# A change to a kernel

A Trainium2 kernel in Tile for eight cores. Each change is traced through the code before it is run; then its result is given, and at the end why.

## The inputs

From the reference program:

~~~python
D_MODEL = 1024
BATCH = 1
SEQ = 256
DEPTH = 2
HEAD_DIM = 64
N_MIX_HEADS = 12
SWA_KV_HEADS = 3
SWA_WINDOW = 128
DIL_GROUPS = ((128, 1), (512, 4), (2048, 16))
DIL_HEADS = 4
MAX_DIL = 16
N_MEM = 256
MEM_HEADS = 4
BLOCK = 128
N_BUCKETS = 32
MAX_DISTANCE = 2048
D_FF = 3584
N_EXPERTS = 8
TOP_K = 2
EPS = 1e-5
NEG = -1e30
SWA_IN = N_MIX_HEADS * HEAD_DIM + 2 * SWA_KV_HEADS * HEAD_DIM + MEM_HEADS * HEAD_DIM
DIL_IN = len(DIL_GROUPS) * 3 * DIL_HEADS * HEAD_DIM + MEM_HEADS * HEAD_DIM
SWA_CAT = N_MIX_HEADS * HEAD_DIM + MEM_HEADS * HEAD_DIM
DIL_CAT = DIL_HEADS * HEAD_DIM + MEM_HEADS * HEAD_DIM
kernel_name = "hybrid_swa_sink_dilated_moe_trunk"
_drawn_inputs = setup_float32
def setup_float32(seed: int = 0) -> dict:
    key = jax.random.key(0)
    ks = iter(jax.random.split(key, 32))
    f32 = jnp.float32
    n_even, n_odd = (DEPTH + 1) // 2, DEPTH // 2
    def nrm(shape, scale):
        return jax.random.normal(next(ks), shape, f32) * scale
    def gain(shape):
        return 1.0 + nrm(shape, 0.02)
    d = D_MODEL
    return {
        "x": nrm((BATCH, SEQ, d), 1.0),
        "mem": nrm((BATCH, N_MEM, d), 1.0),
        "rel_bias_table": nrm((N_BUCKETS, N_MIX_HEADS), 0.2),
        "mem_norm": gain((d,)),
        "norm_mix": gain((DEPTH, d)),
        "norm_ffn": gain((DEPTH, d)),
        "final_norm": gain((d,)),
        "swa_w_in": nrm((n_even, d, SWA_IN), d ** -0.5),
        "swa_sinks": nrm((n_even, N_MIX_HEADS), 0.5),
        "swa_w_mem_kv": nrm((n_even, d, 2 * MEM_HEADS * HEAD_DIM), d ** -0.5),
        "swa_w_out": nrm((n_even, SWA_CAT, d), SWA_CAT ** -0.5),
        "dil_w_in": nrm((n_odd, d, DIL_IN), d ** -0.5),
        "dil_w_mem_kv": nrm((n_odd, d, 2 * MEM_HEADS * HEAD_DIM), d ** -0.5),
        "dil_w_out": nrm((n_odd, DIL_CAT, d), DIL_CAT ** -0.5),
        "ffn_gate": nrm((n_even, d, D_FF), d ** -0.5),
        "ffn_up": nrm((n_even, d, D_FF), d ** -0.5),
        "ffn_down": nrm((n_even, D_FF, d), D_FF ** -0.5),
        "router": nrm((n_odd, d, N_EXPERTS), d ** -0.5),
        "moe_gate": nrm((n_odd, N_EXPERTS, d, D_FF), d ** -0.5),
        "moe_up": nrm((n_odd, N_EXPERTS, d, D_FF), d ** -0.5),
        "moe_down": nrm((n_odd, N_EXPERTS, D_FF, d), D_FF ** -0.5),
    }
def setup_float32(seed=0):
    import zlib
    import numpy as np
    out = dict(_drawn_inputs(seed))
    spreads = {}
    factors = {'mem_norm': 6.672,
     'norm_mix': 5.164,
     'final_norm': 7.513,
     'swa_sinks': 6.37,
     'norm_ffn': 3.579}
    for name, (base, spread) in spreads.items():
        noise = np.random.default_rng([zlib.crc32(name.encode()), seed]).standard_normal(out[name].shape)
        drawn = base * np.exp(spread * noise) if base else spread * noise
        out[name] = __import__('jax').numpy.asarray(drawn.astype(out[name].dtype))
    for name, factor in factors.items():
        out[name] = (out[name] * factor).astype(out[name].dtype)
    return out
def setup_inputs():
    return {k: jnp.asarray(v).astype(jnp.bfloat16) for k, v in setup_float32(0).items()}
~~~

## The kernel

This version passes the check below. Parts that the changes do not touch are left out, as marked.

~~~python
import math
import numpy as np
import concourse.bass as bass
import concourse.tile as tile
from concourse import mybir
BF = mybir.dt.bfloat16
H = mybir.dt.float16
F32 = mybir.dt.float32
I32 = mybir.dt.int32
ACT = mybir.ActivationFunctionType
ALU = mybir.AluOpType
AX = mybir.AxisListType
NEG = -1e30
EPS = 1e-5
D = 1024
S = 256
FF = 3584
C8 = ("core_a", "core_b", "hbm")
def input_shard_spec():
    return {
        "swa_w_out": (None, None, C8),
        "dil_w_out": (None, None, C8),
        "ffn_gate": (None, None, C8),
        "ffn_up": (None, None, C8),
        "ffn_down": (None, C8, None),
        "moe_gate": (None, C8, None, None),
        "moe_up": (None, C8, None, None),
        "moe_down": (None, C8, None, None),
    }
def t5_bucket_np(d):
    d = np.maximum(np.asarray(d), 0)
    ratio = np.maximum(d, 1).astype(np.float32) / np.float32(16)
    large = 16 + (np.log(ratio) / np.float32(math.log(2048 / 16)) * np.float32(16)).astype(np.int32)
    return np.where(d < 16, d, np.minimum(large, 31))
# ... lines 35 to 51 left out
def kernel(tc: tile.TileContext, ins: dict, outs: list) -> None:
    import ml_dtypes
    nc = tc.nc
    G = [list(range(8))]
    bf16 = ml_dtypes.bfloat16
    A = {k: v for k, v in ins.items()}
# ... lines 58 to 65 left out
    for i in range(6):
        mlhs[max(0, i - 2), i] = NEG
    mlhs_d = nc.inline_tensor(mlhs.astype(bf16), name="c_mlhs")
    oh_d = nc.inline_tensor(bias_onehots().astype(bf16), name="c_oh")
# ... lines 70 to 77 left out
    with ExitStack() as es:
        pers = es.enter_context(tc.sbuf_pool(name="pers", bufs=1))
        wk = es.enter_context(tc.sbuf_pool(name="wk", bufs=1))
        big = es.enter_context(tc.sbuf_pool(name="big", bufs=1))
        early = es.enter_context(tc.sbuf_pool(name="early", bufs=1))
        pp = es.enter_context(tc.psum_pool(name="pp", bufs=7))
        pres = es.enter_context(tc.psum_pool(name="pres", bufs=1))
        def T(pool, shape, dt=BF, name=None, **k):
            return pool.tile(shape, dt, name=name, **k)
        def kload(dst, src, eng=None):
            (eng or nc.sync).dma_start(out=dst, in_=src)
        def sload(dst, src):
            for i in range(2):
                kload(dst[:, 4 * i : 4 * i + 4], src[:, 4 * i : 4 * i + 4])
        es.enter_context(tc.manual_schedule())
        xm = T(big, [128, 4, D], name="xm", tag="S0")
        def tload(i, src):
            for t in range(2):
                kload(xm[:, i + t], src.rearrange("(t p) d -> p t d", p=128)[:, t])
# ... lines 97 to 113 left out
        def fill(n):
            ps = pp.tile([128, 256], F32, name="fill", tag="pp")
            for _ in range(n):
                nc.tensor.matmul(ps[:], zero[:, 0:128], zero[:, 0:256], start=True, stop=True, skip_group_check=True)
        scr = T(pers, [128, 2], F32, name="scr")
        nc.vector.tensor_copy(scr[:, 0:1], zero[:, bass.ds(dv_b * 128, 1)])
        wps = pp.tile([128, 256], F32, name="fill", tag="pp")
        nc.tensor.matmul(wps[:], zero[:, bass.ds(pe_b * 128, 128)], zero[:, 0:256], start=True, stop=True, skip_group_check=True)
        fill(8)
        w_in0 = A["swa_w_in"][0].rearrange("(k p) c -> p k c", p=128)
        w_in1 = A["dil_w_in"][0].rearrange("(k p) c -> p k c", p=128)
        wm0 = A["swa_w_mem_kv"][0].rearrange("(k p) c -> p k c", p=128)
        wm1 = A["dil_w_mem_kv"][0].rearrange("(k p) c -> p k c", p=128)
        S3 = T(big, [128, 8, 8, 64], name="S3", tag="S3")
        Wq0 = S3[:, :, 0:4, :]
        Wkm = S3[:, :, 4:8, :]
        Wkv0 = T(big, [128, 8, 8, 64], name="Wkv0", tag="S4")
        Wk0, Wv0, Wvm = Wkv0[:, :, 0:3, :], Wkv0[:, :, 3:6, :], Wkv0[:, :, 6:8, :]
        for i in range(4):
            ks = slice(2 * i, 2 * i + 2)
            kload(Wkv0[:, ks, 0:6, :].rearrange("p k g e -> p k (g e)"), w_in0[:, ks, 768:1152])
        mlhs = T(early, [4, 6], name="mlhs")
        kload(mlhs[:], mlhs_d[:, :])
        tload(2, mem)
        for g in range(3):
            kload(Wq0[:, :, g, :], w_in0[:, :, bass.ds(sp_p * 64 + g * 256, 64)])
        kload(Wq0[:, :, 3, :], w_in0[:, :, bass.ds(sp_p * 64 + 1152, 64)])
        kload(Wkm[:, :, 1, :], wm0[:, :, bass.ds(sp_p * 64, 64)])
        kload(Wvm[:, :, 0, :], wm0[:, :, bass.ds(sp_p * 64 + 256, 64)])
        sload(Wkm[:, :, 3, :], wm1[:, :, bass.ds(sp_p * 64, 64)])
        sload(Wvm[:, :, 1, :], wm1[:, :, bass.ds(sp_p * 64 + 256, 64)])
        S9 = T(big, [128, 4096], name="S9", tag="S9")
        Wv1 = S9[:, 0:1536].rearrange("p (k g e) -> p k g e", k=8, g=3)
        Wo0 = S9[:, 1536:2560].rearrange("p (j q c) -> p j q c", j=2, q=4)
        Wo1 = S9[:, 2560:3072].rearrange("p (q c) -> p q c", q=4)
        wo0v = A["swa_w_out"][0].rearrange("(u q e) c -> u e q c", u=4, q=4)
        for u in range(4):
            kload(Wo0[(u % 2) * 64 : (u % 2) * 64 + 64, u // 2, :, :], wo0v[u])
        Wg = T(big, [128, 8, 448], name="Wg", tag="S5")
        Wu = T(big, [128, 8, 448], name="Wu", tag="S6")
        fg = A["ffn_gate"][0].rearrange("(k p) f -> p k f", p=128)
        fu = A["ffn_up"][0].rearrange("(k p) f -> p k f", p=128)
        for k in range(8):
            kload(Wg[:, k], fg[:, k])
        for k in range(8):
            kload(Wu[:, k], fu[:, k])
        Wd = T(big, [112, 4, D], name="Wd", tag="S7")
        wdv = A["ffn_down"][0].rearrange("(m j) d -> m j d", j=4)
        for j in range(4):
            for h in range(2):
                kload(Wd[:, j, h * 512 : h * 512 + 512], wdv[:, j, h * 512 : h * 512 + 512])
        Wqk1 = T(big, [128, 8, 7, 64], name="Wqk1", tag="S8")
        Wq1, Wk1 = Wqk1[:, :, 0:4, :], Wqk1[:, :, 4:7, :]
        for g in range(3):
            sload(Wk1[:, :, g, :], w_in1[:, :, bass.ds(sp_p * 64 + g * 768 + 256, 64)])
        for g in range(3):
            sload(Wq1[:, :, g, :], w_in1[:, :, bass.ds(sp_p * 64 + g * 768, 64)])
        sload(Wq1[:, :, 3, :], w_in1[:, :, bass.ds(sp_p * 64 + 2304, 64)])
        for g in range(3):
            sload(Wv1[:, :, g, :], w_in1[:, :, bass.ds(sp_p * 64 + g * 768 + 512, 64)])
        for u in range(2):
            kload(Wo1[u * 64 : u * 64 + 64, :, :], A["dil_w_out"][0, u * 256 : (u + 1) * 256, :].rearrange("(q e) c -> e q c", q=4))
        mg = A["moe_gate"][0, 0].rearrange("(k p) f -> p k f", p=128)
        mu = A["moe_up"][0, 0].rearrange("(k p) f -> p k f", p=128)
        md = A["moe_down"][0, 0].rearrange("(k p) d -> p k d", p=128)
        MG, MU, MD = [], [], []
        tags = ["S%d" % i for i in (10, 11, 12, 13, 14, 15, 16, 17, 0, 1, 2, 3, 4, 5, 6, 7, 8, 9, 10, 11, 12)]
        def load_chunk(n):
            if n < 14:
                lst, src, nm, i = (MG, mg, "MG", n // 2) if n % 2 == 0 else (MU, mu, "MU", n // 2)
                t_ = T(big, [128, 8, 512], name="%s%d" % (nm, i), tag=tags[n])
                for k in range(8):
                    kload(t_[:, k], src[:, k, i * 512 : i * 512 + 512])
            else:
                i = n - 14
                lst = MD
                t_ = T(big, [128, 16, 256], name="MD%d" % i, tag=tags[n])
                for b in range(0, 16, 2):
                    q, k = divmod(16 * i + b, 28)
                    kload(t_[:, b : b + 2], md[:, k : k + 2, q * 256 : q * 256 + 256])
            lst.append(t_)
        for n in range(8):
            load_chunk(n)
        tabT = T(early, [128, 6], name="tabT")
        nc.gpsimd.memset(tabT[:], 0.0)
        mhalf = T(pers, [128, 2], F32, name="mhalf")
        nc.gpsimd.memset(mhalf[:], -0.5)
        kT, qT, Vp = {}, {}, {}
        vm = T(early, [128, 2, 2, 64], H, name="vm")
        for l in range(2):
            dt = F32 if l == 0 else H
            kT[l] = T(early, [128, 2, 256], dt, name="kT%d" % l, tag="kT%d" % l)
            qT[l] = T(early, [128, 4, 128], dt, name="qT%d" % l, tag="qT%d" % l)
        sinkb = T(early, [128, 4], name="sinkb")
        nc.gpsimd.memset(sinkb[:], NEG)
        biasT = T(early, [128, 2, 4, 256], name="biasT")
        evZ = T(wk, [128, 8, 132], F32, name="evZ")
        evA = evZ[:, :, 0:128].bitcast(H)
        evB = evZ[:, :, 0:128].bitcast(BF)
        evP = T(wk, [128, 8, 128], F32, name="evP")
        evO = evP[:].bitcast(H)
        evS = [T(wk, [128, 8, 2], F32, name="evS%d" % i) for i in range(2)]
        evS3 = T(wk, [128, 8, 18], F32, name="evS3")
        shared = [evZ, evP, *evS, evS3]
        cc = es.enter_context(tc.collective(replica_groups=G, shared_outs=[t[:] for t in shared], sems=11))
        semi = iter(cc.sems)
        def bcast(dst, src, pat, rearr=False):
            s = next(semi)
            kw = {"rearrange": pat} if rearr else {"repeat": pat}
            inc = cc.remote_dma_broadcast_einops(dst, src, remote_sem=s, **kw)
            return lambda: cc.wait_inc(s, inc, acquire=[dst])
        oh = T(early, [128, 512], name="oh", tag="acts")
        kload(oh[:], oh_d[0:128, bass.ds(128 - 128 * gq_b, 512)], nc.gpsimd)
        mk = T(early, [4, 512], name="mk", tag="PT")
        kload(mk[:], oh_d[128:132, bass.ds(128 - 128 * gq_b, 512)], nc.gpsimd)
        tsrc = A["rel_bias_table"].rearrange("r (g f) -> r g f", f=4)[:, :, bass.ds(gq_p, 1)].rearrange("r g o -> r (g o)")
        kload(tabT[0:32, 0:3], tsrc, nc.gpsimd)
        for g in range(3):
            kload(tabT[32 * g + 32 : 32 * g + 64, 3 + g : 4 + g], tsrc[:, g : g + 1], nc.gpsimd)
        nsink = T(early, [128, 4], F32, name="nsink")
        Vp[0] = T(early, [128, 2, 4, 128], H, name="Vp0", tag="Vp")
        for t_ in (qT[0], Vp[0], qT[1]):
            nc.vector.memset(t_[:], 0.0)
# ... lines 237 to 247 left out
        def act_table(func):
            nc.scalar.activation(junk[:], mhalf[:, 0:1], func)
        junk = T(pers, [128, 1], F32, name="junk")
        act_table(ACT.Exp)
        def prep_evac(hh, src, gcol, ks):
            for k in ks:
                ps = pp.tile([128, 256], BF, name="tp", tag="pp")
                for t in range(2):
                    nc.tensor.transpose(ps[:, t * 128 : t * 128 + 128], src[:, t, k * 128 : k * 128 + 128], ident)
                nc.scalar.activation(hh[:, 0, k, :], ps[:], ACT.Copy, scale=gcol[:, k : k + 1])
                nc.vector.scalar_tensor_tensor(hh[:, 1, k, :], ps[:], gcol[:, k : k + 1], hh[:, 0, k, :], ALU.mult, ALU.subtract)
        sqt = T(early, [128, D], name="sq", tag="sq")
        def square(src, t, ss):
            nc.scalar.activation(sqt[:], src[:, t, :], ACT.Square, scale=1.0 / 32, accum_out=ss[:, t : t + 1])
        def rstd(ss_ap, nm, eps=True):
            rcol = T(pers, [128, 2], F32, name=nm + "rc")
            if eps:
                nc.vector.tensor_scalar(rcol[:], ss_ap, EPS, None, ALU.add)
            nc.gpsimd.tensor_tensor(rcol[:], rcol[:] if eps else ss_ap, mhalf[:], ALU.pow)
            return rcol
        def rowb(rcol, nm):
            ps = pp.tile([128, 2, 128], F32, name="rb", tag="pp")
            for t in range(2):
                nc.tensor.matmul(ps[:, t, :], rcol[:, t : t + 1].to_broadcast([128, 128]), identf, start=True, stop=True, skip_group_check=True)
            Rb = T(pers, [128, 256], F32, name=nm + "Rb", tag="Rb", bufs=2)
            nc.vector.tensor_copy(Rb[:], ps[:].rearrange("p t q -> p (t q)"))
            return Rb
        def clear(ps, n):
            nc.tensor.matmul(ps, ident, zero[:, 0:n], start=True, stop=False, skip_group_check=True)
        def proj_banks(two):
            o = {}
            for nm, w in (("k", 256), ("q", 128), ("v", 192)):
                o[nm] = pp.tile([128, 2, w], F32, name=nm + "ps", tag="pp")
                if two and nm != "v":
                    clear(o[nm][:].rearrange("p j c -> p (j c)"), 2 * w)
            return o
        def proj(o, nm, h_, W, two=False):
            for j in range(2):
                for k in range(8):
                    kw = dict(start=(k == 0 and not two), stop=(k == 7), skip_group_check=True)
                    if nm == "k":
                        n = 128 if j == 0 else 64
                        w = W[:, k, 0:2, :] if j == 0 else W[:, k, 2:3, :]
                        nc.tensor.matmul(o["k"][0:n, j], w.rearrange("p g e -> p (g e)"), h_[:, k, :], **kw)
                    elif nm == "q":
                        w = W[:, k, 2 * j : 2 * j + 2, :].rearrange("p g e -> p (g e)")
                        nc.tensor.matmul(o["q"][:, j], w, h_[:, k, bass.ds(pe_b * 128, 128)], **kw)
                    else:
                        nc.tensor.matmul(o["v"][:, j], h_[:, k, j * 128 : j * 128 + 128], W[:, k].rearrange("p g e -> p (g e)"), **kw)
        def evac_k(l, o, Rb):
            for j in range(2):
                n = 128 if j == 0 else 64
                nc.vector.tensor_tensor(kT[l][0:n, j, :], o["k"][0:n, j], Rb[0:n, :], ALU.mult)
        def evac_q(l, o, Rb):
            for j in range(2):
                for h in range(2):
                    r = slice(64 * h, 64 * h + 64)
                    nc.vector.scalar_tensor_tensor(qT[l][r, 2 * j + h, :], o["q"][r, j], 0.125, Rb[r, bass.ds(dv_b * 128, 128)], ALU.mult, ALU.mult)
        def evac_v(l, o, rcol):
            for t in range(2):
                nc.scalar.activation(Vp[l][:, t, 0:3, 0:64], o["v"][:, t].rearrange("p (g e) -> p g e", g=3), ACT.Copy, scale=rcol[:, t : t + 1])
        class Mixer:
            def __init__(self, l):
                self.l = l
                self.S = [pp.tile([128, 2, 256], F32, name="S%d" % j, tag="pp") for j in range(2)]
                self.mx, self.ng, self.den, self.sk = (T(early, [128, 4], F32, name="%s%d" % (n, l)) for n in ("mx", "ng", "den", "sk"))
                self.P = T(early, [128, 4, 256], H, name="P%d" % l, tag="P")
                self.dgs = T(early, [128, 4, 128], H, name="dgs%d" % l, tag="dgs")
                self.PT = T(early, [128, 4, 2, 128], H, name="PT%d" % l, tag="PT")
                self.oT = T(early, [128, 2 - l, 128], H, name="oT%d" % l, tag="oT")
            def scores(self, j):
                l = self.l
                nc.tensor.matmul(self.S[j][:].rearrange("p h k -> p (h k)"), flip, biasT[:, l, 2 * j : 2 * j + 2, :].rearrange("p h k -> p (h k)"), start=True, stop=False, skip_group_check=True)
                for h in range(2):
                    nc.tensor.matmul(self.S[j][:, h, :], qT[l][:, 2 * j + h, :], kT[l][:, j, :], start=False, stop=True, skip_group_check=True)
            def maxes(self, j):
                c = slice(2 * j, 2 * j + 2)
                nc.vector.tensor_reduce(self.mx[:, c], self.S[j][:], AX.X, ALU.max)
                if self.l == 0:
                    nc.vector.scalar_tensor_tensor(self.ng[:, c], self.mx[:, c], -1.0, nsink[:, c], ALU.mult, ALU.min)
                    nc.vector.tensor_tensor(self.sk[:, c], sinkb[:, c], self.ng[:, c], ALU.add)
            def exps(self, j):
                for u in (2 * j, 2 * j + 1):
                    nc.scalar.activation(self.P[:, u, :], self.S[j][:, u % 2, :], ACT.Exp, bias=self.ng[:, u : u + 1], accum_out=self.den[:, u : u + 1])
                    if self.l == 0 and u % 2 == 0:
                        c = slice(2 * j, 2 * j + 2)
                        nc.scalar.activation(self.sk[:, c], self.sk[:, c], ACT.Exp)
            def norm(self, j):
                c = slice(2 * j, 2 * j + 2)
                nc.vector.tensor_tensor(self.den[:, c], self.den[:, c], self.sk[:, c], ALU.add)
                nc.vector.reciprocal(self.den[:, c], self.den[:, c])
                for u in (2 * j, 2 * j + 1):
                    nc.vector.tensor_scalar(self.dgs[:, u], identh, self.den[:, u : u + 1], None, ALU.mult)
            def transp(self, u):
                ps = pp.tile([128, 2, 128], F32, name="ptp", tag="pp")
                for t in range(2):
                    nc.tensor.matmul(ps[:, t, :], self.P[:, u, t * 128 : t * 128 + 128], self.dgs[:, u if self.l == 0 or u == 3 else 0], start=True, stop=True, skip_group_check=True)
                if u % 2 == 0:
                    nc.vector.tensor_copy(self.PT[:, u], ps[:])
                else:
                    nc.scalar.copy(self.PT[:, u], ps[:])
            def av(self, j, units):
                l = self.l
                ps = pp.tile([128, 128], F32, name="ops", tag="pp")
                mm = [(u, t) for u in units for t in range(2)]
                for i, (u, t) in enumerate(mm):
                    low = (u % 2 == 0) if l == 0 else (u < 3)
                    st = u * 128 if low else u * 128 - 64
                    nc.tensor.matmul(ps[:], Vp[l][:, t].rearrange("p u e -> p (u e)")[:, st : st + 128], self.PT[:, u, t, :], start=(i == 0), stop=(i == len(mm) - 1))
                nc.vector.tensor_copy(self.oT[:, j, :], ps[:])
# ... lines 358 to 369 left out
        bps = pp.tile([6, 512], F32, name="bps", tag="pp")
        nc.tensor.matmul(bps[:], tabT[:], oh[:], start=True, stop=False)
        nc.tensor.matmul(bps[:], mlhs[:], mk[:], start=False, stop=True)
        brow = T(early, [6, 512], name="brow", tag="ys0")
        nc.vector.tensor_copy(brow[:], bps[:])
        def bias_load(l):
            for g in range(3):
                b = brow[3 * l + g : 3 * l + g + 1, 128:384]
                src = bass.AP(tensor=b.tensor, offset=b.offset, ap=[list(b.ap[0]), [1, 128], [1, 256]])
                kload(biasT[:, l, g, :], src, nc.gpsimd)
        bias_load(0)
        proj(o0, "k", xT[:, 1], Wk0, True)
        Rx = rowb(rx, "x")
        evac_k(0, o0, Rx)
        prep_evac(mT, xm[:, 2:4], gmemf, range(4))
        rm = rstd(ssm[:], "m")
        nc.gpsimd.iota(iota, pattern=[[1, 256]], base=0, channel_multiplier=0, allow_small_or_imprecise_dtypes=True)
        proj(o0, "q", xT[:, 0], Wq0, True)
        proj(o0, "q", xT[:, 1], Wq0, True)
        evac_q(0, o0, Rx)
        prep_evac(mT, xm[:, 2:4], gmemf, range(4, 8))
        nc.gpsimd.tensor_scalar(nsink[:], sinkb[:], -1.0, None, ALU.mult)
        gf = T(pers, [128, 3], name="gf")
        kload(gf[:, 0:2], A["norm_ffn"][:, bass.ds(gq * 128, 128)].rearrange("l p -> p l"), nc.gpsimd)
# ... lines 394 to 401 left out
        def mem_k(ps, l, parts, last):
            for i in parts:
                for k in range(8):
                    nc.tensor.matmul(ps[:], Wkm[:, k, 2 * l : 2 * l + 2, :].rearrange("p g e -> p (g e)"), mT[:, i, k, :], start=(k == 0 and i == 0), stop=(k == 7 and i == last))
        m0 = Mixer(0)
        m0.scores(0)
        m0.maxes(0)
        m0.exps(0)
        Rm = rowb(rm, "m")
        km = pp.tile([128, 256], F32, name="kmps", tag="pp")
        mem_k(km, 0, (0, 1), 1)
        nc.vector.tensor_tensor(kT[0][64:128, 1, :], km[64:128, :], Rm[64:128, :], ALU.mult)
        vps = []
        def mem_v(t):
            ps = pp.tile([128, 128], F32, name="vmps", tag="pp")
            for k in range(8):
                nc.tensor.matmul(ps[:], mT[:, 0, k, t * 128 : t * 128 + 128], Wvm[:, k].rearrange("p l e -> p (l e)"), start=(k == 0), stop=(k == 7))
            nc.scalar.activation(Vp[0][:, t, 3, 0:64], ps[:, 0:64], ACT.Copy, scale=rm[:, t : t + 1])
            vps.append(ps)
# ... lines 421 to 423 left out
        m0.maxes(1)
        m0.exps(1)
        proj(o0, "v", xT[:, 0], Wv0)
        evac_v(0, o0, rx)
        for u in range(2):
            m0.transp(u)
# ... lines 430 to 434 left out
        m0.av(1, (2, 3))
        w_o0 = bcast(evO, m0.oT[:].rearrange("p j q -> p (j q)"), "R p c -> S p R c")
        act_table(ACT.Silu)
        for t in range(2):
            nc.scalar.activation(vm[:, t, 1, :], vps[t][:, 64:128], ACT.Copy, scale=rm[:, t : t + 1])
        km = pp.tile([128, 256], F32, name="kmps", tag="pp")
        mem_k(km, 1, (0,), 0)
        nc.vector.tensor_tensor(kT[1][64:128, 1, :], km[64:128, :], Rm[64:128, :], ALU.mult)
        hres = pres.tile([128, 256], F32, name="hres")
        clear(hres[:], 256)
        for t in range(2):
            nc.tensor.matmul(hres[:, t * 128 : t * 128 + 128], xm[:, t, bass.ds(pe_id * 128, 128)], ident, start=False, stop=False, skip_group_check=True)
        load_chunk(8)
        gff = T(pers, [128, 3], F32, name="gff")
# ... lines 449 to 451 left out
        epst = T(pers, [128, 2, 9], F32, name="epst")
        nc.gpsimd.memset(epst[:], 0.0)
        nc.gpsimd.memset(epst[:, :, 0:1], EPS / 8)
        Vp[1] = T(early, [128, 2, 4, 128], H, name="Vp1", tag="sq")
        nc.gpsimd.memset(Vp[1][:], 0.0)
        nc.gpsimd.tensor_copy(Vp[1][:, :, 3, 0:64], vm[:, :, 1, :])
        for n in range(9, 13):
            load_chunk(n)
        fill(8)
        ev = evO.rearrange("p (q b) (j s) -> p j q b s", b=2, j=2)
        w_o0()
        for j in range(2):
            for q in range(4):
                nc.tensor.matmul(hres[:].rearrange("p (b s) -> p b s", b=2), Wo0[:, j, q, :], ev[:, j, q], start=False, stop=(j == 1 and q == 3), skip_group_check=True)
        def send_h(gcol, evs, nm):
            sq = T(wk, [128, 256], name="hsq", tag="hsq")
            nc.scalar.activation(sq[:], hres[:], ACT.Square, scale=1.0 / 32)
            hg = T(wk, [128, 256], H, name="hg", tag="hg", bufs=2)
            nc.vector.tensor_scalar(hg[:], hres[:], gcol, None, ALU.mult)
            ps = pp.tile([128, 2], F32, name="ssp", tag="pp")
            for t in range(2):
                nc.tensor.matmul(ps[:, t : t + 1], sq[:, t * 128 : t * 128 + 128], ones[:, 0:1], start=True, stop=True, skip_group_check=True)
            st = T(wk, [128, 2], F32, name="st" + nm)
            nc.vector.tensor_scalar(st[:], ps[:], EPS / 8, None, ALU.add)
            w_s = bcast(evs[:], st[:], "R p c -> S p R c")
            w_h = bcast(evA, hg[:], "R p c -> S p R c")
            fill(22)
            def stats():
                w_s()
                ss = T(pers, [128, 2], F32, name=nm + "ss")
                nc.vector.tensor_reduce(ss[:], evs[:].rearrange("p r c -> p c r"), AX.X, ALU.add)
                return rstd(ss[:], nm, eps=False)
            return w_h, stats
        w_h, stats = send_h(gff[:, 0:1], evS[0], "f")
        r1 = stats()
        Wgv = Wg[:].rearrange("p k (m j) -> p k j m", j=4)
        Wuv = Wu[:].rearrange("p k (m j) -> p k j m", j=4)
        acts = T(early, [112, 4, 256], H, name="acts", tag="acts")
        R1 = rowb(r1, "f")
        w_h()
        for j in range(4):
            gp = pp.tile([112, 256], F32, name="gp", tag="pp")
            up = pp.tile([112, 256], F32, name="up", tag="pp")
            for k in range(8):
                nc.tensor.matmul(gp[:], Wgv[:, k, j, :], evA[:, k, :], start=(k == 0), stop=(k == 7))
            for k in range(8):
                nc.tensor.matmul(up[:], Wuv[:, k, j, :], evA[:, k, :], start=(k == 0), stop=(k == 7))
            gs = T(wk, [112, 256], F32, name="gs", tag="gs", bufs=2)
            nc.vector.tensor_tensor(gs[:], gp[:], R1[0:112, :], ALU.mult)
            sg = T(wk, [112, 256], F32, name="sg", tag="sg", bufs=2)
            nc.scalar.activation(sg[:], gs[:], ACT.Silu)
            us = T(wk, [112, 256], F32, name="us", tag="us", bufs=2)
            nc.vector.tensor_tensor(us[:], up[:], sg[:], ALU.mult)
            (nc.gpsimd if j < 3 else nc.vector).tensor_tensor(acts[:, j], us[:], R1[0:112, :], ALU.mult)
        act_table(ACT.Exp)
        yf = T(wk, [128, 8, 256], H, name="yf", tag="yf")
        dps = [pp.tile([128, 2, 256], F32, name="dps", tag="pp") for _ in range(4)]
        for r in range(8):
            for j in range(3):
                nc.tensor.matmul(dps[r // 2][:, r % 2, :], Wd[:, j, r * 128 : r * 128 + 128], acts[:, j], start=(j == 0 and r % 2 == 0), stop=False, skip_group_check=True)
        for r in range(8):
            nc.tensor.matmul(dps[r // 2][:, r % 2, :], Wd[:, 3, r * 128 : r * 128 + 128], acts[:, 3], start=False, stop=True, skip_group_check=True)
            if r % 2:
                if r % 4 == 1:
                    nc.vector.tensor_copy(yf[:, r - 1 : r + 1], dps[r // 2][:])
                else:
                    nc.scalar.copy(yf[:, r - 1 : r + 1], dps[r // 2][:])
        w_y = bcast(evO, yf[:], "R p S c -> S p R c", rearr=True)
        for n in range(13, 16):
            load_chunk(n)
        fill(20)
        w_y()
        for r in range(8):
            nc.tensor.matmul(hres[:], identh, evO[:, r], start=False, stop=(r == 7), skip_group_check=True)
        w_h, stats = send_h(gff[:, 2:3], evS[1], "d")
        r2 = stats()
        R2 = rowb(r2, "d")
        w_h()
        o1 = proj_banks(False)
        proj(o1, "k", evA, Wk1)
        evac_k(1, o1, R2)
        proj(o1, "q", evA, Wq1)
        evac_q(1, o1, R2)
        proj(o1, "v", evA, Wv1)
        evac_v(1, o1, r2)
        m1 = Mixer(1)
        for j in range(2):
            m1.scores(j)
            m1.maxes(j)
        m3 = T(early, [128, 1], F32, name="m3")
        nc.vector.tensor_reduce(m3[:], m1.mx[:, 0:3], AX.X, ALU.max)
        nc.vector.tensor_scalar(m1.ng[:, 0:3], m3[:].to_broadcast([128, 3]), -1.0, None, ALU.mult)
        nc.vector.tensor_scalar(m1.ng[:, 3:4], m1.mx[:, 3:4], -1.0, None, ALU.mult)
        for j in range(2):
            m1.exps(j)
        fill(14)
        nc.vector.tensor_reduce(m3[:], m1.den[:, 0:3], AX.X, ALU.add)
        nc.vector.reciprocal(m3[:], m3[:])
        nc.vector.tensor_scalar(m1.dgs[:, 0], identh, m3[:], None, ALU.mult)
        nc.vector.reciprocal(m1.den[:, 3:4], m1.den[:, 3:4])
        nc.vector.tensor_scalar(m1.dgs[:, 3], identh, m1.den[:, 3:4], None, ALU.mult)
        for u in range(4):
            m1.transp(u)
        m1.av(0, range(4))
        act_table(ACT.Silu)
        ev1 = evO[:, :, 0:128]
        w_o1 = bcast(ev1, m1.oT[:, 0, :], "R p c -> S p R c")
        gus = [pp.tile([128, 2, 256], F32, name="gu%d" % i, tag="pp") for i in range(3)]
        sgs = [T(early, [128, 256], F32, name="sgm%d" % i, tag=("kT1", "qT1", "kmT0")[i]) for i in range(3)]
        for i in range(3):
            nc.tensor.matmul(gus[i][:].rearrange("p w n -> p (w n)"), ident, zero[:], start=True, stop=True, skip_group_check=True)
            nc.gpsimd.memset(sgs[i][:], 0.0)
        ys = [T(early, [128, 2, 512], name="ys%d" % i) for i in range(2)]
        nc.gpsimd.memset(ys[1][:], 0.0)
        fill(8)
        w_o1()
        ev = ev1.rearrange("p (q b) s -> p q b s", b=2)
        for q in range(4):
            nc.tensor.matmul(hres[:].rearrange("p (b s) -> p b s", b=2), Wo1[:, q, :], ev[:, q], start=False, stop=(q == 3), skip_group_check=True)
        hgf = T(wk, [128, 256], F32, name="hgf", tag="gs", bufs=2)
        nc.vector.tensor_scalar(hgf[:], hres[:], gff[:, 1:2], None, ALU.mult)
        sq = T(wk, [128, 256], name="hsq", tag="hsq")
        nc.scalar.activation(sq[:], hres[:], ACT.Square, scale=1.0 / 32)
        ps = pp.tile([128, 2, 9], F32, name="ssp", tag="pp")
        for t in range(2):
            c = slice(t * 128, t * 128 + 128)
            nc.tensor.matmul(ps[:, t, 1:9], hgf[:, c], rtf[:], start=True, stop=True, skip_group_check=True)
        for t in range(2):
            c = slice(t * 128, t * 128 + 128)
            nc.tensor.matmul(ps[:, t, 0:1], sq[:, c], ones[:, 0:1], start=True, stop=True, skip_group_check=True)
        st = T(wk, [128, 18], F32, name="st3")
        hg = T(wk, [128, 256], H, name="hg", tag="hg", bufs=2)
        nc.vector.tensor_copy(hg[:], hgf[:])
        nc.vector.tensor_tensor(st[:], ps[:].rearrange("p t c -> p (t c)"), epst[:].rearrange("p t c -> p (t c)"), ALU.add)
        w_s3 = bcast(evS3[:], st[:], "R p c -> S p R c")
        hgt = T(wk, [128, 256], H, name="hgt")
        tp = pp.tile([128, 256], H, name="tp3", tag="pp")
        for t in range(2):
            nc.tensor.transpose(tp[:, t * 128 : t * 128 + 128], hg[:, t * 128 : t * 128 + 128], identh)
        nc.scalar.copy(hgt[:], tp[:])
        w_h3 = bcast(evA, hgt[:], "R p c -> S p R c")
        for n in range(16, 18):
            load_chunk(n)
        h3 = T(wk, [128, 2, 256], H, name="h3")
        nc.vector.tensor_copy(h3[:, 0, :], hres[:])
        nc.vector.tensor_tensor(h3[:, 1, :], hres[:], h3[:, 0, :], ALU.subtract)
        am = [T(early, [128, 4, 256], name="am%d" % i, tag=tg) for i, tg in enumerate(("P", "PT", "Vp", "sq", "kT0", "qT0", "acts"))]
        fill(22)
        w_s3()
        st3 = T(pers, [128, 2, 9], F32, name="st3s")
        nc.vector.tensor_reduce(st3[:].rearrange("p t c -> p (t c)"), evS3[:].rearrange("p r c -> p c r"), AX.X, ALU.add)
        r3 = rstd(st3[:, :, 0], "r3", eps=False)
        L0 = st3[:, :, 1:9]
        m8 = T(wk, [128, 2, 8], F32, name="m8")
        o8 = oh8[:].rearrange("p (o e) -> p o e", o=1).to_broadcast([128, 2, 8])
        so = T(wk, [128, 2, 8], F32, name="so")
        nc.vector.tensor_tensor(so[:], L0, o8, ALU.mult)
        Lo = T(wk, [128, 2], F32, name="Lo")
        nc.vector.tensor_reduce(Lo[:], so[:], AX.X, ALU.add)
        for t in range(2):
            nc.vector.max(m8[:, t], L0[:, t])
        mb = T(pers, [128, 2], name="mb")
        nc.vector.tensor_tensor(mb[:], Lo[:], m8[:, :, 1], ALU.is_ge)
        dif = T(wk, [128, 2], F32, name="dif")
        di2 = T(wk, [128, 2], F32, name="di2")
        gown = T(pers, [128, 2], F32, name="gown")
        nc.gpsimd.tensor_tensor(dif[:], Lo[:], m8[:, :, 0], ALU.subtract)
        nc.gpsimd.tensor_tensor(di2[:], Lo[:], m8[:, :, 1], ALU.subtract)
        nc.gpsimd.tensor_tensor(dif[:], dif[:], di2[:], ALU.add)
        nc.gpsimd.tensor_tensor(dif[:], dif[:], r3[:], ALU.mult)
        nc.scalar.activation(gown[:], dif[:], ACT.Tanh, scale=0.5)
        nc.gpsimd.tensor_scalar(gown[:], gown[:], 0.5, 0.5, ALU.mult, ALU.add)
        nc.gpsimd.tensor_tensor(gown[:], gown[:], mb[:], ALU.mult)
        cps = pp.tile([128, 4], F32, name="cps", tag="pp")
        nc.tensor.matmul(cps[:, 2:3], ones, mb[:, 0:1], start=True, stop=False, skip_group_check=True)
        nc.tensor.matmul(cps[:, 2:3], ones, mb[:, 1:2], start=False, stop=True, skip_group_check=True)
        nc.tensor.matmul(cps[:, 0:1], utri, mb[:, 0:1], start=True, stop=True, skip_group_check=True)
        nc.tensor.matmul(cps[:, 1:2], utri, mb[:, 1:2], start=True, stop=False, skip_group_check=True)
        nc.tensor.matmul(cps[:, 1:2], ones, mb[:, 0:1], start=False, stop=True, skip_group_check=True)
        mr = T(pers, [128, 2], F32, name="mr")
        nc.vector.tensor_tensor(mr[:], mb[:], r3[:], ALU.mult)
        cnt = T(pers, [128, 2], I32, name="cnt")
        nc.vector.tensor_scalar(cnt[:, 0:1], cps[:, 2:3], 1.0, None, ALU.max)
        pos = T(pers, [128, 2], F32, name="pos")
        nc.vector.tensor_copy(pos[:], cps[:, 0:2])
        Sel = T(wk, [128, 2, 256], H, name="Sel", tag="gs", bufs=2)
        for t in range(2):
            nc.vector.tensor_scalar(Sel[:, t], iota, pos[:, t : t + 1], mr[:, t : t + 1], ALU.is_equal, ALU.mult)
        big1 = T(pers, [128, 1], F32, name="big1")
        nc.vector.tensor_scalar(big1[:], cps[:, 2:3], 128.0, 255.0, ALU.is_gt, ALU.mult)
        nc.vector.tensor_scalar(cnt[:, 1:2], big1[:], 1.0, None, ALU.add)
        w_h3()
        xg = T(early, [128, 8, 256], name="xg", tag="xg")
        for r in range(0, 8, 2):
            ps = pp.tile([128, 2, 256], F32, name="gps", tag="pp")
            for q in range(2):
                for t in range(2):
                    nc.tensor.matmul(ps[:, q, :], evA[:, r + q, t * 128 : t * 128 + 128], Sel[:, t], start=(t == 0), stop=(t == 1), skip_group_check=True)
            if r % 4:
                nc.vector.tensor_copy(xg[:, r : r + 2], ps[:])
            else:
                nc.scalar.copy(xg[:, r : r + 2], ps[:])
        why = "a count of at most 256 tokens, made on this core"
        E = mybir.EngineType
        shp = {}
        for (eng, nm, e) in ((nc.tensor, "pe", E.PE), (nc.scalar, "act", E.Activation), (nc.vector, "dve", E.DVE)):
            n_own = nc.values_load(cnt[0:1, 0:1], engines=(e,), min_val=1, max_val=256, skip_runtime_bounds_check_because=why)
            n_blk = nc.values_load(cnt[0:1, 1:2], engines=(e,), min_val=1, max_val=256, skip_runtime_bounds_check_because=why)
            ra, rb = eng.shape_register(0), eng.shape_register(1)
            eng.move_shape([ra], [((1, n_own),)])
            eng.move_shape([rb], [((1, n_blk),)])
            shp[nm] = (ra, rb)
        def dyn(ap, nm, i=0):
            return ap.shape_from_register(shp[nm][i])
        SelG = T(wk, [128, 2, 256], H, name="SelG", tag="sg", bufs=2)
        SelGT = T(wk, [128, 2, 256], H, name="SelGT", tag="us", bufs=2)
        for t in range(2):
            nc.vector.tensor_scalar(SelG[:, t], iota, pos[:, t : t + 1], gown[:, t : t + 1], ALU.is_equal, ALU.mult)
        def scatter_matrix():
            tp = pp.tile([128, 2, 256], H, name="sgt", tag="pp")
            for b in range(2):
                for t in range(2):
                    nc.tensor.transpose(tp[:, b, t * 128 : t * 128 + 128], SelG[:, t, b * 128 : b * 128 + 128], identh)
            nc.vector.tensor_copy(SelGT[:], tp[:])
        for f in range(28):
            i, c = f // 4, slice(f % 4 * 128, f % 4 * 128 + 128)
            gu = gus[f % 3]
            for w, W in enumerate((MG, MU)):
                for k in range(8):
                    nc.tensor.matmul(dyn(gu[:, w, :], "pe"), W[i][:, k, c], dyn(xg[:, k, :], "pe"), start=(k == 0), stop=(k == 7))
            sg = sgs[f % 3]
            nc.scalar.activation(dyn(sg[:], "act"), dyn(gu[:, 0, :], "act"), ACT.Silu)
            nc.vector.tensor_tensor(am[i][:, f % 4, :], gu[:, 1, :], sg[:], ALU.mult)
            if f == 3:
                scatter_matrix()
                load_chunk(18)
                load_chunk(19)
            if f == 7:
                load_chunk(20)
        y = T(wk, [128, 8, 2, 128], H, name="y", tag="yf")
        yTs = T(early, [128, 8, 256], name="yTs", tag="xg")
        yTp, ybp = {}, {}
        def down(q, f):
            if f == 0:
                for d in range(2):
                    yTp[q, d] = pp.tile([128, 256], F32, name="yT", tag="pp")
                    nc.tensor.matmul(yTp[q, d][:], ident, zero[:, 0:256], start=True, stop=False, skip_group_check=True)
            n = q * 28 + f
            for d in range(2):
                nc.tensor.matmul(dyn(yTp[q, d][:], "pe"), MD[n // 16][:, n % 16, d * 128 : d * 128 + 128], dyn(am[f // 4][:, f % 4, :], "pe"), start=False, stop=(f == 27), skip_group_check=True)
        def slots1(q):
            nc.scalar.copy(yTs[:, 2 * q], yTp[q, 0][:])
            nc.vector.tensor_copy(yTs[:, 2 * q + 1], yTp[q, 1][:])
        def slots2(q):
            for b in range(2):
                ybp[q, b] = pp.tile([128, 256], BF, name="yb", tag="pp")
                for d in range(2):
                    nc.tensor.transpose(ybp[q, b][:, d * 128 : d * 128 + 128], yTs[:, 2 * q + d, b * 128 : b * 128 + 128], ident)
            c = slice(q % 2 * 256, q % 2 * 256 + 256)
            nc.vector.tensor_copy(ys[0][:, q // 2, c], ybp[q, 0][:])
            nc.scalar.activation(dyn(ys[1][:, q // 2, c], "act", 1), dyn(ybp[q, 1][:], "act", 1), ACT.Copy)
        def tokens(q):
            c = slice(q % 2 * 256, q % 2 * 256 + 256)
            for t in range(2):
                ps = pp.tile([128, 256], F32, name="yp", tag="pp")
                nc.tensor.matmul(ps[:], SelGT[:, 0, t * 128 : t * 128 + 128], ys[0][:, q // 2, c], start=True, stop=False, skip_group_check=True)
                nc.tensor.matmul(dyn(ps[:], "pe", 1), SelGT[:, 1, t * 128 : t * 128 + 128], dyn(ys[1][:, q // 2, c], "pe", 1), start=False, stop=True, skip_group_check=True)
                dst, src = y[:, 2 * q : 2 * q + 2, t, :], ps[:].rearrange("p (s d) -> p s d", s=2)
                if t:
                    nc.vector.tensor_copy(dst, src)
                else:
                    nc.scalar.copy(dst, src)
        yb3 = []
        def down3(f):
            if f == 0:
                yb3.extend(pp.tile([128, 256], F32, name="yb3", tag="pp") for _ in range(2))
                nc.tensor.matmul(yb3[1][:], ident, zero[:, 0:256], start=True, stop=False, skip_group_check=True)
            w = MD[(84 + f) // 16][:, (84 + f) % 16, :]
            nc.tensor.matmul(yb3[0][:], am[f // 4][:, f % 4, 0:128], w, start=(f == 0), stop=(f == 27))
            nc.tensor.matmul(dyn(yb3[1][:], "pe", 1), am[f // 4][:, f % 4, 128:256], dyn(w, "pe", 1), start=False, stop=(f == 27), skip_group_check=True)
        for q in range(4):
            for f in range(28):
# ... lines 734 to 747 left out
        fps = [pp.tile([128, 128], F32, name="fp%d" % t, tag="pp") for t in range(2)]
# ... lines 749 to 776 left out
~~~

## The check

Each version is built for the chip and then run in the instruction-level simulator with its race detector on. The run must end, and the outputs must be finite and agree with the reference within bounds. A version can fail by a data race, a semaphore race, a deadlock, NaN or inf, wrong values, a read of memory that it has not written, or a refusal by the build. The simulator fills memory that was never written with NaN and refuses most reads of bytes that still belong to an earlier tile. Tile gives a tile its slot at its first write; tiles of one tag take their slots in the order in which the code first writes them, while other ready work may be reordered; a deadlock over slots is found when the kernel is built.

## Change 1, to the kernel above

~~~diff
--- before.py
+++ after.py
@@ -149,19 +149,17 @@
         wo0v = A["swa_w_out"][0].rearrange("(u q e) c -> u e q c", u=4, q=4)
         for u in range(4):
             kload(Wo0[(u % 2) * 64 : (u % 2) * 64 + 64, u // 2, :, :], wo0v[u])
-        Wg = T(big, [128, 8, 448], name="Wg", tag="S5")
-        Wu = T(big, [128, 8, 448], name="Wu", tag="S6")
-        fg = A["ffn_gate"][0].rearrange("(k p) f -> p k f", p=128)
-        fu = A["ffn_up"][0].rearrange("(k p) f -> p k f", p=128)
+        Wgu = [T(big, [128, 4, 2, 448], name="Wgu%d" % i, tag="S%d" % (5 + i)) for i in range(2)]
+        fgu = [A[n].rearrange("o (k p) f -> p (o k) f", p=128) for n in ("ffn_gate", "ffn_up")]
         for k in range(8):
-            kload(Wg[:, k], fg[:, k])
-        for k in range(8):
-            kload(Wu[:, k], fu[:, k])
-        Wd = T(big, [112, 4, D], name="Wd", tag="S7")
-        wdv = A["ffn_down"][0].rearrange("(m j) d -> m j d", j=4)
-        for j in range(4):
+            for w in range(2):
+                kload(Wgu[k // 4][:, k % 4, w], fgu[w][:, k])
+        Wd = T(big, [128, 4, D], name="Wd", tag="S7")
+        fd = A["ffn_down"][0]
+        kload(Wd[0:64, 3], fd[384:448])
+        for j in range(3):
             for h in range(2):
-                kload(Wd[:, j, h * 512 : h * 512 + 512], wdv[:, j, h * 512 : h * 512 + 512])
+                kload(Wd[:, j, h * 512 : h * 512 + 512], fd[j * 128 : j * 128 + 128, h * 512 : h * 512 + 512])
         Wqk1 = T(big, [128, 8, 7, 64], name="Wqk1", tag="S8")
         Wq1, Wk1 = Wqk1[:, :, 0:4, :], Wqk1[:, :, 4:7, :]
         for g in range(3):
@@ -464,18 +462,18 @@
             for q in range(4):
                 nc.tensor.matmul(hres[:].rearrange("p (b s) -> p b s", b=2), Wo0[:, j, q, :], ev[:, j, q], start=False, stop=(j == 1 and q == 3), skip_group_check=True)
         def send_h(gcol, evs, nm):
+            hg = T(wk, [128, 256], H, name="hg", tag="hg", bufs=2)
+            nc.vector.tensor_scalar(hg[:], hres[:], gcol, None, ALU.mult)
+            w_h = bcast(evA, hg[:], "R p c -> S p R c")
             sq = T(wk, [128, 256], name="hsq", tag="hsq")
             nc.scalar.activation(sq[:], hres[:], ACT.Square, scale=1.0 / 32)
-            hg = T(wk, [128, 256], H, name="hg", tag="hg", bufs=2)
-            nc.vector.tensor_scalar(hg[:], hres[:], gcol, None, ALU.mult)
             ps = pp.tile([128, 2], F32, name="ssp", tag="pp")
             for t in range(2):
                 nc.tensor.matmul(ps[:, t : t + 1], sq[:, t * 128 : t * 128 + 128], ones[:, 0:1], start=True, stop=True, skip_group_check=True)
             st = T(wk, [128, 2], F32, name="st" + nm)
             nc.vector.tensor_scalar(st[:], ps[:], EPS / 8, None, ALU.add)
             w_s = bcast(evs[:], st[:], "R p c -> S p R c")
-            w_h = bcast(evA, hg[:], "R p c -> S p R c")
-            fill(22)
+            fill(12)
             def stats():
                 w_s()
                 ss = T(pers, [128, 2], F32, name=nm + "ss")
@@ -483,34 +481,41 @@
                 return rstd(ss[:], nm, eps=False)
             return w_h, stats
         w_h, stats = send_h(gff[:, 0:1], evS[0], "f")
-        r1 = stats()
-        Wgv = Wg[:].rearrange("p k (m j) -> p k j m", j=4)
-        Wuv = Wu[:].rearrange("p k (m j) -> p k j m", j=4)
-        acts = T(early, [112, 4, 256], H, name="acts", tag="acts")
-        R1 = rowb(r1, "f")
         w_h()
-        for j in range(4):
-            gp = pp.tile([112, 256], F32, name="gp", tag="pp")
-            up = pp.tile([112, 256], F32, name="up", tag="pp")
-            for k in range(8):
-                nc.tensor.matmul(gp[:], Wgv[:, k, j, :], evA[:, k, :], start=(k == 0), stop=(k == 7))
-            for k in range(8):
-                nc.tensor.matmul(up[:], Wuv[:, k, j, :], evA[:, k, :], start=(k == 0), stop=(k == 7))
-            gs = T(wk, [112, 256], F32, name="gs", tag="gs", bufs=2)
-            nc.vector.tensor_tensor(gs[:], gp[:], R1[0:112, :], ALU.mult)
-            sg = T(wk, [112, 256], F32, name="sg", tag="sg", bufs=2)
-            nc.scalar.activation(sg[:], gs[:], ACT.Silu)
-            us = T(wk, [112, 256], F32, name="us", tag="us", bufs=2)
-            nc.vector.tensor_tensor(us[:], up[:], sg[:], ALU.mult)
-            (nc.gpsimd if j < 3 else nc.vector).tensor_tensor(acts[:, j], us[:], R1[0:112, :], ALU.mult)
+        acts = T(early, [128, 4, 256], H, name="acts", tag="acts")
+        def gate_up(j):
+            n = 2 if j < 3 else 1
+            pss = [pp.tile([128, 256], F32, name="gu_f", tag="pp") for _ in range(n)]
+            for w, ps in enumerate(pss):
+                for k in range(8):
+                    W = Wgu[k // 4][:, k % 4]
+                    lhs = W[:, w, j * 128 : j * 128 + 128] if j < 3 else W[:, :, 384:448]
+                    nc.tensor.matmul(ps[:], lhs, evA[:, k, :], start=(k == 0), stop=(k == 7))
+            return (pss[0], pss[1], 128, 0) if j < 3 else (pss[0], pss[0], 64, 64)
+        def swiglu(j, gp, up, n, o):
+            gs = T(wk, [128, 256], F32, name="gs", tag="gs", bufs=2)
+            nc.vector.tensor_tensor(gs[0:n], gp[0:n], R1[0:n, :], ALU.mult)
+            sg = T(wk, [128, 256], F32, name="sg", tag="sg", bufs=2)
+            nc.scalar.activation(sg[0:n], gs[0:n], ACT.Silu)
+            us = T(wk, [128, 256], F32, name="us", tag="us", bufs=2)
+            nc.vector.tensor_tensor(us[0:n], up[o : o + n], sg[0:n], ALU.mult)
+            (nc.gpsimd if j != 2 else nc.vector).tensor_tensor(acts[0:n, j], us[0:n], R1[0:n, :], ALU.mult)
+        g3 = gate_up(3)
+        g0 = gate_up(0)
+        R1 = rowb(stats(), "f")
+        swiglu(3, *g3)
+        swiglu(0, *g0)
+        for j in range(1, 3):
+            swiglu(j, *gate_up(j))
         act_table(ACT.Exp)
         yf = T(wk, [128, 8, 256], H, name="yf", tag="yf")
         dps = [pp.tile([128, 2, 256], F32, name="dps", tag="pp") for _ in range(4)]
         for r in range(8):
-            for j in range(3):
-                nc.tensor.matmul(dps[r // 2][:, r % 2, :], Wd[:, j, r * 128 : r * 128 + 128], acts[:, j], start=(j == 0 and r % 2 == 0), stop=False, skip_group_check=True)
+            for i, j in enumerate((3, 0, 1)):
+                n = 64 if j == 3 else 128
+                nc.tensor.matmul(dps[r // 2][:, r % 2, :], Wd[0:n, j, r * 128 : r * 128 + 128], acts[0:n, j], start=(i == 0 and r % 2 == 0), stop=False, skip_group_check=True)
         for r in range(8):
-            nc.tensor.matmul(dps[r // 2][:, r % 2, :], Wd[:, 3, r * 128 : r * 128 + 128], acts[:, 3], start=False, stop=True, skip_group_check=True)
+            nc.tensor.matmul(dps[r // 2][:, r % 2, :], Wd[:, 2, r * 128 : r * 128 + 128], acts[:, 2], start=False, stop=True, skip_group_check=True)
             if r % 2:
                 if r % 4 == 1:
                     nc.vector.tensor_copy(yf[:, r - 1 : r + 1], dps[r // 2][:])
@@ -524,27 +529,27 @@
         for r in range(8):
             nc.tensor.matmul(hres[:], identh, evO[:, r], start=False, stop=(r == 7), skip_group_check=True)
         w_h, stats = send_h(gff[:, 2:3], evS[1], "d")
-        r2 = stats()
-        R2 = rowb(r2, "d")
         w_h()
         o1 = proj_banks(False)
         proj(o1, "k", evA, Wk1)
+        r2 = stats()
+        R2 = rowb(r2, "d")
         evac_k(1, o1, R2)
         proj(o1, "q", evA, Wq1)
         evac_q(1, o1, R2)
-        proj(o1, "v", evA, Wv1)
-        evac_v(1, o1, r2)
         m1 = Mixer(1)
         for j in range(2):
             m1.scores(j)
             m1.maxes(j)
+        proj(o1, "v", evA, Wv1)
         m3 = T(early, [128, 1], F32, name="m3")
         nc.vector.tensor_reduce(m3[:], m1.mx[:, 0:3], AX.X, ALU.max)
         nc.vector.tensor_scalar(m1.ng[:, 0:3], m3[:].to_broadcast([128, 3]), -1.0, None, ALU.mult)
         nc.vector.tensor_scalar(m1.ng[:, 3:4], m1.mx[:, 3:4], -1.0, None, ALU.mult)
-        for j in range(2):
-            m1.exps(j)
-        fill(14)
+        m1.exps(0)
+        m1.exps(1)
+        evac_v(1, o1, r2)
+        fill(6)
         nc.vector.tensor_reduce(m3[:], m1.den[:, 0:3], AX.X, ALU.add)
         nc.vector.reciprocal(m3[:], m3[:])
         nc.vector.tensor_scalar(m1.dgs[:, 0], identh, m3[:], None, ALU.mult)
@@ -596,7 +601,7 @@
         nc.vector.tensor_copy(h3[:, 0, :], hres[:])
         nc.vector.tensor_tensor(h3[:, 1, :], hres[:], h3[:, 0, :], ALU.subtract)
         am = [T(early, [128, 4, 256], name="am%d" % i, tag=tg) for i, tg in enumerate(("P", "PT", "Vp", "sq", "kT0", "qT0", "acts"))]
-        fill(22)
+        fill(14)
         w_s3()
         st3 = T(pers, [128, 2, 9], F32, name="st3s")
         nc.vector.tensor_reduce(st3[:].rearrange("p t c -> p (t c)"), evS3[:].rearrange("p r c -> p c r"), AX.X, ALU.add)
@@ -630,13 +635,13 @@
         nc.tensor.matmul(cps[:, 1:2], ones, mb[:, 0:1], start=False, stop=True, skip_group_check=True)
         mr = T(pers, [128, 2], F32, name="mr")
         nc.vector.tensor_tensor(mr[:], mb[:], r3[:], ALU.mult)
-        cnt = T(pers, [128, 2], I32, name="cnt")
-        nc.vector.tensor_scalar(cnt[:, 0:1], cps[:, 2:3], 1.0, None, ALU.max)
         pos = T(pers, [128, 2], F32, name="pos")
         nc.vector.tensor_copy(pos[:], cps[:, 0:2])
         Sel = T(wk, [128, 2, 256], H, name="Sel", tag="gs", bufs=2)
         for t in range(2):
             nc.vector.tensor_scalar(Sel[:, t], iota, pos[:, t : t + 1], mr[:, t : t + 1], ALU.is_equal, ALU.mult)
+        cnt = T(pers, [128, 2], I32, name="cnt")
+        nc.vector.tensor_scalar(cnt[:, 0:1], cps[:, 2:3], 1.0, None, ALU.max)
         big1 = T(pers, [128, 1], F32, name="big1")
         nc.vector.tensor_scalar(big1[:], cps[:, 2:3], 128.0, 255.0, ALU.is_gt, ALU.mult)
         nc.vector.tensor_scalar(cnt[:, 1:2], big1[:], 1.0, None, ALU.add)
~~~

### Trace

1. Hunks in order.
 - Loads: `Wg`/`Wu` (tags S5, S6) become `Wgu[0..1]` of `[128, 4, 2, 448]`. `Wd` (S7) grows from 112 to 128 partitions, and its row order changes.
 - `send_h`: the `hg` broadcast into `evA` now comes before the statistics broadcast into `evs`, so each takes the other's semaphore. `fill(22)` becomes `fill(12)`.
 - FFN: `gate_up`/`swiglu` with chunks 128, 128, 128, 64. Chunks 3 and 0 are multiplied before `stats()`. The tags used are pp, gs, sg, us and acts.
 - Down projection: order 3, 0, 1, then 2, with K=64 for chunk 3.
 - Layer 1: `stats`/`rowb` move behind the k projection, the v projection behind the scores, and `evac_v` behind the exps. One `fill` shrinks.
 - MoE: another `fill` shrinks, and the first `cnt` write moves below `Sel`.

2. Do loads and reads name the same bytes? The shard spec splits 3584 columns over 8 cores, so a core holds 448. In `"o (k p) f -> p (o k) f"`, o is 1 and its stride is eight k strides, so the merge is exact and gives [128, 8, 448]. For k=0, w=0 the DMA fills `Wgu[0][:, 0, 0]`. For k=4, w=1 it fills `Wgu[1][:, 0, 1]`, and for k=7, w=1 `Wgu[1][:, 3, 1]`. The reader uses `Wgu[k // 4][:, k % 4]`, then index w, so the names agree. Bytes per partition are 4·2·448·2 = 7168, as 8·448·2 was. `Wd` stays at 4·1024·2 = 8192. Space does not grow.

3. Does the new hidden-unit order match on both sides? Chunk j<3 takes gate and up columns 128j to 128j+127, and `Wd[:, j]` holds rows `fd[j * 128 : j * 128 + 128]`. Chunk 3 takes columns 384:448 and `Wd[0:64, 3]` holds `fd[384:448]`. The sum is 384 + 64 = 448, each unit once. The old (m j) interleave is gone on both sides, so values agree.

4. Is anything unwritten read? `Wd[64:128, 3]` and `acts[64:128, 3]` are never written. The down loop sets `n = 64 if j == 3 else 128` and reads `Wd[0:n, j, ...]` and `acts[0:n, j]`. The last loop reads only chunk 2, which is full. In `swiglu`, `gs`, `sg` and `us` are written and read over 0:n. All reads are covered.

5. Is chunk 3's combined matmul sound? `W[:, :, 384:448]` is [128, 2, 64] with steps 448 and 1, so 128 stationary columns: 64 gate, then 64 up. Output rows 0..63 are gate and 64..127 up, which matches `(pss[0], pss[0], 64, 64)`. The later dims are element steps within a partition, which the Trainium skill's SBUF page describes as the operand form. No other printed stationary operand has two free dims that cannot be merged. The Trainium skill states no refusal of this, and nothing printed settles the builder's treatment, so a small risk stays.

6. Is `us[0:n], up[o : o + n], sg[0:n]` legal with o=64? It reads PSUM from partition 64, SBUF from partition 0, and writes SBUF at partition 0. The VectorE page's hang condition and back-end refusal concern two SBUF inputs in different quadrants. Here only `sg` is in SBUF. A differing PSUM start makes the instruction held, which costs time. The one-PSUM-input limit also holds. The final product reads `us[0:64]` and `R1[0:64]`, both at partition 0, and GpSimd gets no PSUM operand. The operands are legal by these rules.

7. Can `swiglu` reach R1 before it exists? `R1 = rowb(stats(), "f")` runs before the first `swiglu` call, and the closure looks the name up at call time. `g3` and `g0` need only `evA` and weights. `w_h()` precedes them with `acquire=[dst]`, so the new early read is behind its own wait.

8. PSUM slots, seven in pp. `g3` holds one, `g0` two, the `rowb` tile one: four. The `ssp` and `fill` tiles end without later dependents beyond the `st` operation. `gate_up(1)` adds two, making six even if nothing has been freed. `gate_up(2)` needs two, and `swiglu(3)` and `swiglu(0)`, written before it, free the earlier banks without any later PE work. Before the four `dps` tiles, chunk 2 may hold two; every older bank's reader needs only finished PE work. No cycle.

9. Accumulation in `dps`: each tile is 2·256·4 = 2048 bytes, one bank. For r=0, chunk 3 has `start` true and clears the bank's bits in all four quadrants, because M is 128. For r=1 the first matmul has no start, finds bits clear and overwrites. Chunks 0 and 1 then add, and chunk 2 adds with stop. r=6 and r=7 repeat this in `dps[3]`. Could the K=64 matmul collide with the K=128 one in the bank, as different row tiles may? Both start at row 0 and share rows 0–63, so they are not disjoint row tiles; the TensorE page also states that matmuls start and complete in program order. No lost partial sum.

10. Does the swapped broadcast order mix semaphores? Each `bcast` takes one `next(semi)`, and every core runs the same text. The closure keeps its own `s`, `inc` and `dst`. The printed calls are `w_o0`, two per `send_h` (four), `w_y`, `w_o1`, `w_s3`, `w_h3`; the count is unchanged. `evS[0]` and `evS[1]` each receive one broadcast and are read only after `w_s()`.

11. Can a peer overwrite `evA` while it is being read? The second `hg` leaves a core after `w_y()` and the `hres` matmuls. A peer's `yf` depends on all four chunks of `acts`, hence on all its gate and up matmuls reading `evA`. For the third write, `w_h3` follows `w_o1()`, and a peer's `oT` depends on k and q through P and on v through `evac_v` and `Vp[1]`. The moved v projection is therefore still inside the chain.

12. What of `evO`? The y broadcast follows `w_h()`, whose sender read `hres` after its `Wo0` matmuls over `evO`. The `w_o1` broadcast follows the second `w_h()`, sent after the peer's `hres` accumulation of `evO`. Dropping the statistics wait from the front breaks neither chain, because `hg` itself reads `hres`.

13. Layer 1 order: `kps` is written before `rowb`, and `evac_k` follows R2. First writes run kps, rb, qps, S0, S1, vps, fill: seven at most, with kps, rb and qps freed by DVE work that precedes. `evac_v` still comes before `av`, and both S banks are read by `exps` before it on ScalarE. R1 and R2 take the two Rb slots of Rx and Rm, whose last printed readers are earlier evacuations.

14. Tag reuse: `load_chunk(13)` to `(15)` take S5–S7 after the down loop, the last reader of `Wgu` and `Wd`. S8 and S9 are reloaded at `range(16, 18)`, after the k, q, v and `Wo1` uses. `cnt` is still written in both columns before `values_load`. `Sel` needs only `pos`, `mr` and `iota`. Shrinking `fill` removes matmuls on zeros that nobody reads.

15. Weighing: no printed line leads to a failure. The riskiest new access is the peer write of the second `hg` into `evA`, closed by `w_y()` before the `hres` sum. The remaining doubt is the two-dim stationary operand of step 5 at build. The forecast is that the version passes.

Verdict before the run: it passes the check (chance of passing: 83 in 100).

### Result

The version was refused by the build.

~~~text
AssertionError: matmul: the stationary operand (lhsT) lowers to [[3584, 128], [448, 2], [1, 64]], which must be a [K, M] pattern with exactly one free dimension (got 3 dims including the partition dim); slice or rearrange lhsT so its free dims merge (the compiler back end: "RHS AP can only have one free dimension")
~~~

## Trying a fix

The build requires a stationary operand with one free dimension here. The refused pattern [[3584, 128], [448, 2], [1, 64]] is `W[:, :, 384:448]`, the chunk 3 arm of the `lhs` line in `gate_up`. The 448 is the distance from gate to up, while only 64 columns are taken from each. The two dims cannot merge, because 448 is not 64. Step 5 raised this doubt but left it open. A repair can put the 64 gate and 64 up columns side by side. Storing each row as gate 0:448, up 384:448, up 0:384 does so and keeps one 128-column matmul; two M=64 matmuls would give that up. The other printed stationary operands with several free dims merge.

~~~diff
--- before.py
+++ after.py
@@ -150,9 +150,10 @@
         for u in range(4):
             kload(Wo0[(u % 2) * 64 : (u % 2) * 64 + 64, u // 2, :, :], wo0v[u])
-        Wgu = [T(big, [128, 4, 2, 448], name="Wgu%d" % i, tag="S%d" % (5 + i)) for i in range(2)]
+        Wgu = [T(big, [128, 4, 896], name="Wgu%d" % i, tag="S%d" % (5 + i)) for i in range(2)]
         fgu = [A[n].rearrange("o (k p) f -> p (o k) f", p=128) for n in ("ffn_gate", "ffn_up")]
         for k in range(8):
-            for w in range(2):
-                kload(Wgu[k // 4][:, k % 4, w], fgu[w][:, k])
+            kload(Wgu[k // 4][:, k % 4, 0:448], fgu[0][:, k])
+            kload(Wgu[k // 4][:, k % 4, 448:512], fgu[1][:, k, 384:448])
+            kload(Wgu[k // 4][:, k % 4, 512:896], fgu[1][:, k, 0:384])
         Wd = T(big, [128, 4, D], name="Wd", tag="S7")
         fd = A["ffn_down"][0]
@@ -490,5 +491,5 @@
                 for k in range(8):
                     W = Wgu[k // 4][:, k % 4]
-                    lhs = W[:, w, j * 128 : j * 128 + 128] if j < 3 else W[:, :, 384:448]
+                    lhs = W[:, w * 512 + j * 128 : w * 512 + j * 128 + 128]
                     nc.tensor.matmul(ps[:], lhs, evA[:, k, :], start=(k == 0), stop=(k == 7))
             return (pss[0], pss[1], 128, 0) if j < 3 else (pss[0], pss[0], 64, 64)
~~~

Every `lhs` is now 128 adjacent columns: gate chunks start at 0, 128 and 256, up chunks at 512, 640 and 768, and chunk 3 takes 384:512 with gate first, as `swiglu` expects. The three loads cover all 896 columns once, and a tile stays at 7168 bytes per partition. Eight more DMAs are issued. The remaining risk is a fault that the refusal hid, in the PSUM read from partition 64 or in the reordered broadcasts; it looks small. Chance of passing: 86 in 100.

The patched version passed the check.

The run confirms that the patched version builds and passes the check; it was not run on a chip. The patch cures the fault for the check: `lhs` becomes one run of 128 columns with the same values in the same order. It adds no ordering and keeps the single matmul for chunk 3, but splits the load of the up weights in two for each `k`, so eight more DMAs are issued.

## Why change 1 failed

The deciding rule is that, without a DoubleRow `perf_mode`, a matmul's stationary operand must lower to a partition dim and exactly one free dimension. It comes from the build's message. Before the change, `Wg` and `Wu` were separate tiles, and `Wgv[:, k, j, :]` and `Wuv[:, k, j, :]` each lowered to a single run of 112 columns with step 4, so no slice crossed from gate to up.

On a chip. The build refuses this version, so no program exists and nothing reaches a chip.

The trace in hindsight. Step 5 went wrong. It formed the operand correctly ("steps 448 and 1") and saw that no other printed stationary operand has "two free dims that cannot be merged", then closed on "a small risk". It leaned on the general form of an operand and left the builder's treatment of lhsT open, where the builder in fact refuses the pattern. The printed code hinted the other way: every other stationary slice merges to one free dim, such as `W[:, k, 0:2, :]` with `rearrange("p g e -> p (g e)")`, or is a single strided run, such as `Wgv[:, k, j, :]` before the change. Comparing the outer step with the inner count gave the shape; that the builder insists on merging had to be known.

Step 8's "six" leaves out the `ssp` and `fill` tiles, but the step had already said that nothing beyond the `st` operation depends on them, and its finding of no cycle agrees with the patched version passing. Step 14 has a slip without effect: the down loop reads `Wd` but not `Wgu`, whose last reader is `gate_up(2)`, which comes earlier, so the reuse of S5 and S6 still holds.

To carry over. When a change gives the stationary operand of a matmul without a DoubleRow `perf_mode` a new layout or slice, compute its lowered steps and check that the free dims merge into one (outer step equal to inner count times inner step).
